# A change to a kernel

A Trainium2 kernel in raw Bass. Each change is traced through the code before it is run; then its result is given, and at the end why.

## The inputs

From the reference program:

~~~python
D_MODEL = 2048
BATCH = 1
SEQ = 512
DEPTH = 1
DEC_BATCH = 8
DEC_SEQ = 1
PAST_LEN = 512
PAGE_SIZE = 128
ATTN_HEADS = 8
ATTN_HEAD_DIM = 128
IDX_HEADS = 16
IDX_HEAD_DIM = 64
TOPK_MAX = 256
Q_BLOCK = 128
RET_HEADS = 8
RET_DK = 128
RET_DV = 128
RET_CHUNK = 128
ROPE_BASE = 10000.0
D_FF = 4 * D_MODEL
EPS = 1e-6
MIX_WIDTH = ATTN_HEADS * ATTN_HEAD_DIM + RET_HEADS * RET_DV
PROJ_SPLITS = (ATTN_HEADS * ATTN_HEAD_DIM, ATTN_HEAD_DIM, ATTN_HEAD_DIM,
               IDX_HEADS * IDX_HEAD_DIM, IDX_HEAD_DIM, IDX_HEADS,
               RET_HEADS * RET_DK, RET_HEADS * RET_DK, RET_HEADS * RET_DV, RET_HEADS * RET_DV)
PROJ_WIDTH = sum(PROJ_SPLITS)
kernel_name = 'dsa_retention_parallel_hybrid_step'
_drawn_inputs = setup_inputs
def setup_inputs(seed: int = 0) -> dict:
    key = jax.random.key(seed)
    ks = jax.random.split(key, 17)
    n_pages = PAST_LEN // PAGE_SIZE
    used = DEC_BATCH * n_pages
    n_pool = used + max(1, used // 4)
    f32 = jnp.float32
    gamma = 1.0 - jnp.exp2(-5.0 - jnp.arange(RET_HEADS, dtype=f32))
    ret_std = jnp.sqrt(1.0 / (1.0 - gamma ** 2)) * (RET_DK ** -0.5)
    page_table = jax.random.permutation(ks[6], n_pool)[:used].reshape(DEC_BATCH, n_pages).astype(jnp.int32)
    return {
        'x_prompt': jax.random.normal(ks[0], (BATCH, SEQ, D_MODEL), f32),
        'x_sample': jax.random.normal(ks[1], (DEC_BATCH, DEC_SEQ, D_MODEL), f32),
        'cache_k': jax.random.normal(ks[2], (n_pool, PAGE_SIZE, ATTN_HEAD_DIM), f32),
        'cache_v': jax.random.normal(ks[3], (n_pool, PAGE_SIZE, ATTN_HEAD_DIM), f32),
        'cache_idx_k': jax.random.normal(ks[4], (n_pool, PAGE_SIZE, IDX_HEAD_DIM), f32),
        'state_ret': jax.random.normal(ks[5], (DEC_BATCH, RET_HEADS, RET_DK, RET_DV), f32) * ret_std[None, :, None, None],
        'page_table': page_table,
        'norm1_g': 1.0 + 0.02 * jax.random.normal(ks[7], (D_MODEL,), f32),
        'w_in': jax.random.normal(ks[8], (D_MODEL, PROJ_WIDTH), f32) * (D_MODEL ** -0.5),
        'idx_k_norm_g': 1.0 + 0.02 * jax.random.normal(ks[9], (IDX_HEAD_DIM,), f32),
        'idx_k_norm_b': 0.02 * jax.random.normal(ks[10], (IDX_HEAD_DIM,), f32),
        'w_out': jax.random.normal(ks[11], (MIX_WIDTH, D_MODEL), f32) * (MIX_WIDTH ** -0.5),
        'norm2_g': 1.0 + 0.02 * jax.random.normal(ks[12], (D_MODEL,), f32),
        'w_up': jax.random.normal(ks[13], (D_MODEL, D_FF), f32) * (D_MODEL ** -0.5),
        'w_down': jax.random.normal(ks[14], (D_FF, D_MODEL), f32) * (D_FF ** -0.5),
        'final_norm_g': 1.0 + 0.02 * jax.random.normal(ks[15], (D_MODEL,), f32),
    }
def setup_inputs(seed=0):
    import zlib
    import numpy as np
    out = dict(_drawn_inputs(seed))
    spreads = {}
    factors = {'norm2_g': 3.364, 'final_norm_g': 2.733}
    for name, (base, spread) in spreads.items():
        noise = np.random.default_rng([zlib.crc32(name.encode()), seed]).standard_normal(out[name].shape)
        drawn = base * np.exp(spread * noise) if base else spread * noise
        out[name] = __import__('jax').numpy.asarray(drawn.astype(out[name].dtype))
    for name, factor in factors.items():
        out[name] = (out[name] * factor).astype(out[name].dtype)
    return out
~~~

## The kernel

This version passes the check below. Parts that the changes do not touch are left out, as marked.

~~~python
from contextlib import ExitStack, contextmanager
import concourse.bass as bass
from concourse import mybir
P = 128
D = 2048
KT = D // P
NP_, NS = 512, 8
T = NP_ + NS
HT = T // 2
QB = NP_ // P
NH = 8
IH, ID = 16, 64
# ... lines 13 to 16 left out
DFF = 4 * D
# ... lines 18 to 23 left out
OFF_QA, OFF_KA, OFF_VA, OFF_QI = 0, 1024, 1152, 1280
# ... lines 25 to 31 left out
UP_GROUPS = DFF // (2 * P)
DOWN_GROUPS = 4
# ... lines 34 to 48 left out
class Chain:
    def __init__(self, eng, sem):
        self.eng, self.sem, self.n, self.at = eng, sem, 0, 0
    def __call__(self, ins):
        ins.then_inc(self.sem, 1)
        self.n += 1
        self.eng.wait_ge(self.sem, self.at + self.n)
    def mark(self, ins):
        ins.then_inc(self.sem, 1)
        self.n += 1
        return self.n
    def wait(self, n):
        self.eng.wait_ge(self.sem, self.at + n)
# ... lines 62 to 69 left out
def build(nc, x_prompt, x_sample, cache_k, cache_v, cache_idx_k, state_ret, page_table, norm1_g, w_in,
# ... lines 71 to 73 left out
    with ctx:
# ... lines 75 to 77 left out
        def sem(name):
            return ctx.enter_context(nc.semaphore(name))
# ... lines 80 to 86 left out
        x_in = at("x_in", M0, [P, QB, D])
# ... lines 88 to 90 left out
        xr = at("xr", R0, [P, KT, T])
# ... lines 92 to 114 left out
        for name, shape, dt, nbytes in (
                ("rb", [P, T], F32, 2080), ("ones", [P, P], F32, 512), ("gcol", [P, 48], F32, 192),
                ("st", [P, 88], F32, 352), ("const", [P, 376], F32, 1504), ("kt", [P, T], F32, 2080),
# ... lines 118 to 123 left out
        rb, ones, gcol, st, const, kt, vtok, vs, kit, wi, am, pt_i = small.values()
# ... lines 125 to 128 left out
        xs_in = at("xs_in", H0, [NS, D])
# ... lines 130 to 182 left out
        out_t = at("out_t", M0, [P, QB, D])
        out_s = at("out_s", HI, [NS, D])
# ... lines 185 to 195 left out
        Z = ctx.enter_context(nc.psum_tensor("psum", [P, 8, 512], F32))
        G, B = Z[:, 0:4, :], Z[:, 4:8, :]
        wsum_p = Z[:, 6:8, :].rearrange("p a n -> p (a n)")
        def pair(p, rows=P):
            return G[0:rows, 2 * p:2 * p + 2, 0:HT]
# ... lines 201 to 229 left out
        def blk_of(g, which):
            i = ("22", "21", "11", "12").index(which)
# ... lines 232 to 235 left out
        def had_block(g, which):
            i = ("22", "21", "11", "12").index(which)
            if is_up(g):
                return (g - 2, i) if g >= 2 else None
            n = 4 * (g - UP_GROUPS) + i
            if n >= DOWN_BLOCKS:
                return UP_GROUPS + (n - DOWN_BLOCKS) // 4, (n - DOWN_BLOCKS) % 4
            return UP_GROUPS - 2 + n // 4, n % 4
        def squares_of(g):
            if g == UP_GROUPS - 1:
                return hb[:, :, :].rearrange("p c n -> p (c n)")
            return Z[:, 0:3, :].rearrange("p a n -> p (a n)")[:, 0:5 * HT]
        def weight_sum(g):
            if g > TAIL_GROUP:
                return wsum_s[:, :]
            return wsum_p
        def flat(x):
            return x.rearrange("p k c -> p (k c)")
        s_raw = [sem(f"weights_loaded_{u}") for u in range(2)]
        s_hi, s_lo, s_used = sem("weights_hi"), sem("weights_lo"), sem("weights_used")
        s_evac = sem("tile_taken")
        s_x = [sem(f"x_loaded_{u}") for u in range(5)]
        (s_cst, s_rot, s_gr, s_lng, s_pt, s_set, s_ssq, s_gt, s_gc, s_xt, s_xr, s_a0h, s_a0, s_spill, s_var, s_sqrt,
         s_diag, s_rbm, s_rbd, s_y, s_yd, s_kvo, s_lnv, s_lns, s_ln, s_kit, s_kitd, s_is, s_rl, s_ic) = (
            sem(n) for n in (
                "consts_loaded", "rotary_loaded", "gains_loaded", "ln_loaded", "pages_listed", "set_up",
                "squares_summed", "gains_turned", "gains_ready", "x_turned", "xr_ready", "a0_hi", "a0_ready", "x_spilled",
                "var_ready", "sqrt_ready", "diag_ready", "rms_spread", "rms_ready", "kv_turned", "kv_taken",
                "kv_stored", "ln_var", "ln_sqrt", "ln_done", "kit_turned", "kit_ready",
                "index_dots", "index_relu", "index_added"))
        (s_pi, s_pk, s_pv, s_qis, s_st, s_sk, s_ss, s_sr, s_sw, s_scs, s_ams, s_qam, s_at, s_ak, s_aq, s_ax,
         s_nms, s_exps, s_ps, s_dg, s_apt, s_so) = (
            sem(n) for n in (
                "ipages_loaded", "kpages_loaded", "vpages_loaded", "sample_iq", "ipages_turned", "sample_ik",
                "sample_dots", "sample_relu", "sample_weighed", "sample_scores", "sample_mask", "sample_q",
                "kpages_turned", "sample_k", "sample_qk", "mask_spread", "sample_max", "sample_exp", "sample_p",
                "own_diag", "sample_p_turned", "sample_o"))
        (s_qc, s_swap, s_rq, s_rk, s_xp, s_xd, s_nm, s_exp, s_pn, s_dh, s_rs, s_rst, s_rso, s_vbd, s_sq,
         s_th, s_hs, s_head) = (
            sem(n) for n in (
                "head_q", "halves_swapped", "ret_q", "ret_k", "head_bank_full", "head_bank_taken", "head_max",
                "head_exp", "head_p", "decay_loaded", "state_loaded", "prompt_state_stored",
                "sample_state_stored", "values_diagonal", "ret_squared", "gate_tanh",
                "ret_sqrt", "head_done"))
        (s_t1h, s_t1p, s_t1, s_xb, s_n2, s_n2m, s_n2v, s_n2s, s_nf, s_nfm, s_nfv, s_nfs, s_yt,
         s_yx, s_ye, s_out, s_rn, s_chain) = (
            sem(n) for n in (
                "mixed_hi", "mixed_lo_pool", "mixed_lo", "x_back", "sum2", "sum2_spread", "var2", "sqrt2",
                "sumf", "sumf_spread", "varf", "sqrtf", "y_scaled", "y_turned",
                "y_taken", "y_stored", "rmsf_ready", "vector_step"))
        s_blk = [sem(f"block_loaded_{u}") for u in range(BLOCKS)]
        s_kept = [sem(f"x_kept_{u}") for u in range(2)]
        s_acc = [sem(f"x_again_{u}") for u in range(4)]
        s_seg = [[sem(f"hidden_loaded_{c}_{s}") for s in range(SLOTS)] for c in range(2)]
        (s_hx, s_th4, s_ths, s_tl4, s_h2, s_t3, s_t2s, s_bh, s_bld, s_blp, s_ld, s_sum, s_ta, s_td, s_rel, s_sqh,
         s_comb, s_hch, s_hcl, s_hid, s_sqf, s_ssq2, s_p7a, s_scl, s_s22, s_sqx, s_end) = (
            sem(n) for n in (
                "h2_scaled", "t4_t1_hi", "t4_t1_summed", "t4_t1_lo", "h2_kept", "t3_ready", "t2_summed", "blocks_hi",
                "blocks_lo", "blocks_lo_pool", "weights_lo_vector", "weights_summed", "taken_scalar", "taken_vector",
                "hidden_rectified", "hidden_squared", "hidden_summed", "hidden_hi", "hidden_lo", "hidden_stored",
                "y_squared", "y_squares_added", "last_product_half",
                "hidden_scaled", "weight_sum_started", "last_x_squared", "last_tiles_done"))
        s_fin = [sem("rows_scaled_vector"), sem("rows_scaled_scalar")]
        block = ctx.enter_context(nc.Block())
        @block.sync
        def _(sp):
            def load_unit(slot, n, src, cols=P):
                if not isinstance(n, int) or n >= 2:
                    sp.wait_ge(s_lo, n - 1)
                sp.dma_start(w_raw[:, slot, :, 0:cols], src.rearrange("(k p) c -> p k c", p=P)).then_inc(s_raw[slot], 16)
            def rows(w, half, col, cols=P):
# ... lines 307 to 316 stand in the diff
            load_unit(1, 3, rows(w_in, 1, OFF_KI, KIWI), KIWI)
            sp.wait_ge(s_pt, 16)
            def qi_unit(i, u):
                load_unit(u % 2, unit_of(TILE_QI) + 4 * i + u, rows(w_in, u % 2, OFF_QI + 256 * i + P * (u // 2)))
            def load_page(j, *caches):
                page = sp.value_load(pt_i[0:1, one(j)])
                for dst, cache, s in caches:
                    sp.dma_start(dst[:, one(j), :], cache[one(page), :, :].rearrange("a p d -> p a d")).then_inc(s, 16)
            qi_unit(0, 0)
            qi_unit(0, 1)
            sp.wait_ge(s_spill, 32)
            sp.wait_ge(s_a0, KT)
            qi_unit(0, 2)
            qi_unit(0, 3)
            with sp.Fori(1, 4) as i:
# ... lines 332 to 337 left out
            with sp.Fori(0, 4) as i:
                for u in range(4):
                    load_unit(u % 2, unit_of(TILE_QA) + 4 * i + u, rows(w_in, u % 2, OFF_QA + 256 * i + P * (u // 2)))
                    for v in range(2):
                        load_page(8 * i + 2 * u + v, (kpages, cache_k, s_pk), (vpages, cache_v, s_pv))
            load_unit(0, unit_of(TILE_VA), rows(w_in, 0, OFF_VA))
            load_unit(1, unit_of(TILE_VA) + 1, rows(w_in, 1, OFF_VA))
            with sp.Fori(0, NH) as i:
                for u in range(8):
                    off = (OFF_VR, OFF_QR, OFF_KR, OFF_GR)[u // 2]
                    load_unit(u % 2, unit_of(TILE_HEAD) + 8 * i + u, rows(w_in, u % 2, off + P * i))
# ... lines 349 to 354 left out
            for n, (t, half) in enumerate(((0, 0), (1, 0), (0, 1), (1, 1))):
                load_unit(n % 2, unit_of(TILE_OUT) + n, rows(w_out, half, P * t))
            def out_units(i):
                for u in range(4):
                    load_unit(u % 2, unit_of(TILE_OUT) + 4 * i + u, rows(w_out, u % 2, 256 * i + P * (u // 2)))
            def load_block(g, which):
# ... lines 361 to 371 left out
                else:
                    c, gg = divmod(g - UP_GROUPS, DOWN_GROUPS)
                    col = 4 * P * gg + 2 * P * nn
# ... lines 375 to 377 left out
            def keep_x(j):
                sp.wait_ge(s_evac, TILE_OUT + 2 * j + 2)
                sp.dma_start(x2_dram[:, 2 * j:2 * j + 2, :], xr[:, 2 * j:2 * j + 2, :]).then_inc(s_kept[j % 2], 16)
# ... lines 381 to 393 left out
            for u, (t, half) in enumerate(((14, 0), (15, 0), (14, 1), (15, 1))):
                load_unit(u % 2, unit_of(TILE_OUT) + 28 + u, rows(w_out, half, P * t))
# ... lines 396 to 417 left out
            def load_x(q):
                sp.dma_start(xr[:, 4 * q:4 * q + 4, :], x2_dram[:, 4 * q:4 * q + 4, :]).then_inc(s_acc[q], 16)
# ... lines 420 to 423 left out
            for g in range(GROUPS):
# ... lines 425 to 449 left out
                if g >= UP_GROUPS:
                    c, gg = divmod(g - UP_GROUPS, DOWN_GROUPS)
                    if c == 0 and gg < 3:
                        load_x(gg + 1)
                    if c + 1 < CHUNKS:
                        for s in (((0, 1), (2, 3), (4, 5), (6,)) if c else ((), (0, 1, 2), (3, 4), (5, 6)))[gg]:
                            load_hidden(c + 1, s)
            for n, (s, count, tb, half) in enumerate(PIECES):
                sp.wait_ge(s_fin[s], count)
                cols = slice(half * D // 2, (half + 1) * D // 2)
                sp.dma_start(y_p[0, tb * P:(tb + 1) * P, cols], out_t[:, tb, cols]).then_inc(s_out, 16)
# ... lines 461 to 464 left out
        def _(pool):
            def low(n, four_i=0, cols=P):
# ... lines 467 to 469 left out
                nc.gpsimd.tensor_tensor(w_lo[:, slot, :, 0:cols], w_raw[:, raw, :, 0:cols],
                                        w_hi[:, slot, :, 0:cols].bitcast(F32), ALU.subtract).then_inc(s_lo, 1)
# ... lines 472 to 475 left out
            for n in range(6):
                low(n, cols=KIWI if n in (2, 3) else P)
# ... lines 478 to 502 left out
        def _(pe):
            def unit(n, slot, hi, lo, out, first, last, k0=0, cols=P, ready=None):
                pe.wait_ge(s_lo, n + 1)
                for k in range(8):
                    if ready:
                        ready(k0 + k)
                    for half in range(2):
                        for part, (w, a) in enumerate(((w_hi, hi), (w_hi, lo), (w_lo, hi))):
                            last_mm = nc.tensor.matmul(
                                out[:, half, :], w[:, slot, k, 0:cols], a[:, k0 + k, half * HT:(half + 1) * HT],
                                start=(first and k == 0 and part == 0), stop=(last and k == 7 and part == 2))
                return last_mm
            def tile(m, m_static, n, base_unit, cols=P, ready=None, between=None):
                out = pair(m_static % 2)[0:cols]
                if m_static >= 2:
                    pe.wait_ge(s_evac, m - 1)
                a = unit(n, base_unit % RING, a_hi, a_lo, out, True, False, 0, cols, ready)
                a.then_inc(s_used, 1)
                if between:
                    between()
                b = unit(n + 1, (base_unit + 1) % RING, a_hi, a_lo, out, False, True, 8, cols, ready)
                b.then_inc(s_used, 1)
            def x_split(k):
                pe.wait_ge(s_a0, k + 1)
            def mixed_split(k):
                if k < NH:
                    pe.wait_ge(s_t1p, k + 1)
                else:
                    pe.wait_ge(s_t1, k + 1 - NH)
            def h2_split(k):
                pe.wait_ge(s_t2, k + 1)
            def turn(out, x, n):
                return nc.tensor.transpose(out, x, ident[0:n, 0:n])
            def mm(out, lhsT, rhs, start=True, stop=True):
                return nc.tensor.matmul(out, lhsT, rhs, start=start, stop=stop, skip_group_check=True)
            pe.wait_ge(s_cst, 16)
            pe.wait_ge(s_x[4], 16)
            for f in range(KT):
                last = turn(G[:, 0, f * NS:(f + 1) * NS], xs_in[:, f * P:(f + 1) * P], NS)
# ... lines 542 to 556 stand in the diff
                    mm(B[:, 0, tb * P:(tb + 1) * P], ones[:, :], rdiag[:, tb, :])
                mm(B[:, 1, 0:NS], ones[0:NS, :], rdiag[0:NS, 4, 0:NS]).then_inc(s_rbm, 1)
            def turn_tokens(src, rows_, m, b):
                pe.wait_ge(s_evac, m + 1)
                for tb in range(QB):
                    last = turn(B[:, b, tb * rows_:(tb + 1) * rows_], src[:, tb * P:(tb + 1) * P], rows_)
                last.then_inc(s_y, 1)
                turn(B[0:NS, b + 1, 0:rows_], src[:, NP_:T], rows_).then_inc(s_y, 1)
            def turn_kiwi():
                pe.wait_ge(s_rbd, 1)
                turn_tokens(kiwi, KIWI, 1, 0)
            def turn_index_keys():
                pe.wait_ge(s_ln, 1)
                pe.wait_ge(s_yd, 4)
                for tb in range(QB):
                    last = turn(B[:, 0, tb * P:(tb + 1) * P], ki_dup[:, tb, :], P)
                last.then_inc(s_kit, 1)
                turn(B[:, 1, 0:NS], ki_dup[0:NS, 4, :], NS)
                turn(B[:, 1, NS:2 * NS], zw[:, :, :].rearrange("b c h -> b (c h)"), NS).then_inc(s_kit, 1)
# ... lines 576 to 599 left out
            for step in range(NS + 2):
                if step < NS:
                    if step >= 2:
                        pe.wait_ge(s_sk, step - 1)
                    for g in range(0, PAGES, 2):
                        last = turn(G[:, step % 2, g // 2 * P:(g // 2 + 1) * P],
                                    ipages[:, PAGES * step + g:PAGES * step + g + 2, :].rearrange("p a d -> p (a d)"), P)
                    last.then_inc(s_st, 1)
                if step >= 2:
                    b = step - 2
                    pe.wait_ge(s_sk, b + 1)
                    for half in range(2):
                        last = mm(G[:, 2 + half, 0:257], qis[:, P * b:P * b + P], kis[:, b % 2, half, :],
# ... lines 613 to 624 left out
            for step in range(NS + 1):
                if step < NS:
                    if step >= 2:
                        pe.wait_ge(s_ak, step - 1)
                    for g in range(PAGES):
                        last = turn(B[:, step % 2, g * P:(g + 1) * P], kpages[:, PAGES * step + g, :], P)
# ... lines 631 to 640 left out
                if step == 2:
                    pe.wait_ge(s_ams, 1)
                    for half in range(2):
                        last = mm(G[0:64, 2 + half, 0:257], expand, score_s[:, 257 * half:257 * half + 257])
                    last.then_inc(s_ax, 1)
            def turn_sample_probs():
                pe.wait_ge(s_ps, 1)
                for g in range(PAGES):
                    last = turn(B[:, 0, g * 64:(g + 1) * 64], p_s[:, g * P:(g + 1) * P], 64)
# ... lines 650 to 662 left out
            with pe.Fori(0, NH) as i:
# ... lines 664 to 670 left out
                def values_and_scores():
# ... lines 672 to 674 left out
                    for k in range(QB):
                        last = turn(B[:, x, k * P:(k + 1) * P], rv[:, k * P:(k + 1) * P], P)
                    last.then_inc(s_xp, 1)
                    turn(B[0:NS, fill(1), 0:P], rv[:, NP_:T], P).then_inc(s_xp, 1)
# ... lines 679 to 682 left out
                def output_and_decay():
# ... lines 684 to 694 left out
                    for k in range(QB):
                        last = turn(B[:, x, k * P:(k + 1) * P], rk[:, k * P:(k + 1) * P], P)
                    last.then_inc(s_xp, 1)
                    turn(B[0:NS, fill(16), 0:P], rk[:, NP_:T], P).then_inc(s_xp, 1)
# ... lines 699 to 702 left out
                for k in range(QB):
                    x = fill(6 + k)
                    for b in range(k, QB):
                        last = turn(B[:, x, (b - k) * P:(b - k + 1) * P],
# ... lines 707 to 728 left out
                for n, cols in enumerate((slice(0, NP_), slice(NP_, T))):
                    pe.wait_ge(s_sq, 2 * i + 1 + n)
                    mm(B[:, fill(22 + n), 0:cols.stop - cols.start], ones[:, :], rv[:, cols]).then_inc(s_xp, 1)
            for n, (t, half) in enumerate(((0, 0), (1, 0), (0, 1), (1, 1))):
# ... lines 733 to 735 left out
                unit(n, n % RING, a_hi, a_lo, pair((TILE_OUT + t) % 2), half == 0, half == 1, 8 * half,
                     ready=mixed_split).then_inc(s_used, 1)
# ... lines 738 to 740 left out
            for n, (t, half) in enumerate(((14, 0), (15, 0), (14, 1), (15, 1))):
# ... lines 742 to 751 left out
            def product(g, s, out, moving_hi, moving_lo, per, start, ready=None, half=0, of=1):
                slot = ring(SLOTS * g + s)
                for k in range(per):
                    if ready:
                        ready(k)
                    at_ = of * k + half
                    for part, (w, a) in enumerate(((w_hi, moving_hi), (w_hi, moving_lo), (w_lo, moving_hi))):
# ... lines 759 to 778 left out
            def block_split(n):
                def ready(k):
                    if k in (0, 7):
                        pe.wait_ge(s_bld, n if k == 0 else n + 3)
                return ready
            def up(g):
                a, x = 3, 4
                for s in range(SLOTS):
# ... lines 787 to 808 left out
                    product(g, s, Z[:, bank, 0:HT], hi, lo, 8, s in (0, 1, 2, 3),
                            ready={0: pair_split, 2: block_split(1), 3: block_split(2), 4: block_split(3)}.get(s)
                            if g == 0 else None).then_inc(s_used, 1)
            def turn_rows(f, b=6):
                pe.wait_ge(s_yt, f + 1)
                for tb in range(QB):
                    turn(Z[:, b, tb * P:(tb + 1) * P], yt[:, f % 4, tb * P:(tb + 1) * P], P)
                turn(Z[0:NS, b + 1, 0:P], yt[:, f % 4, NP_:T], P).then_inc(s_yx, 1)
            def down(g):
                c, gg = divmod(g - UP_GROUPS, DOWN_GROUPS)
                for s in range(SLOTS):
# ... lines 820 to 834 left out
                    if gg == 0:
# ... lines 836 to 844 left out
                    if g > TAIL_GROUP and s < 4:
                        f = 4 * (gg - 1) + s
# ... lines 847 to 860 left out
            for n, x in enumerate((sqe[:, 1, :], sqe[:, 0, :], ssum[:, :])):
# ... lines 862 to 867 left out
                for tb in range(5):
                    tok = slice(tb * P, min(tb * P + P, T))
                    last = mm(Z[0:tok.stop - tok.start, 2, 8 * n + tb:8 * n + tb + 1], x[:, tok], ones[:, 0:1])
            last.then_inc(s_nfm, 1)
            pe.wait_ge(s_ye, KT - 2)
            turn_rows(KT - 1)
        @block.scalar
        def _(act):
            def high(n, four_i=0, cols=P):
                act.wait_ge(s_raw[n % 2], 8 * four_i + 16 * (n // 2 + 1))
                if n >= RING:
                    act.wait_ge(s_used, four_i + n - 3)
                nc.scalar.copy(w_hi[:, n % RING, :, 0:cols], w_raw[:, n % 2, :, 0:cols]).then_inc(s_hi, 1)
            def act_fn(out, in_, fn, **kw):
                return nc.scalar.activation(out, in_, fn, **kw)
# ... lines 883 to 907 stand in the diff
            high(3, cols=KIWI)
            act.dma_start(cs[:, :, :], rotary).then_inc(s_rot, 16)
            for n, g in enumerate((idx_k_norm_g, idx_k_norm_b)):
                act.dma_start(lng[:, n, :], g[None, :].to_broadcast([P, ID])).then_inc(s_lng, 16)
            for n in range(4, 10):
                if n == 6:
                    act.dma_start(xt_dram[:, KT // 2:, :], xr[:, KT // 2:, :]).then_inc(s_spill, 16)
                high(n)
            act.wait_ge(s_yd, 2)
            act.dma_start(k_p[0].rearrange("(k p) d -> p k d", p=P), kout[:, :, :]).then_inc(s_kvo, 16)
            act.dma_start(k_s.rearrange("b o d -> (b o) d"), kout_s[:, :]).then_inc(s_kvo, 16)
            act.wait_ge(s_lnv, 1)
            act_fn(st[:, 10:15], st[:, 5:10], ACT.Sqrt).then_inc(s_lns, 1)
            act.wait_ge(s_ln, 1)
            act.dma_start(ik_p[0].rearrange("(k p) d -> p k d", p=P), ki_dup[:, 0:QB, 0:ID]).then_inc(s_rst, 16)
            act.dma_start(ik_s.rearrange("b o d -> (b o) d"), ki_dup[0:NS, 4, 0:ID]).then_inc(s_rso, 16)
            with act.Fori(0, 3) as i:
                for u in range(4):
                    high(unit_of(TILE_QI) + 6 + u, 4 * i)
            for n in range(unit_of(TILE_QA) + 2, unit_of(TILE_QA) + 4):
                high(n)
            j = 0
            for h in range(IH):
                for b in range(1, QB):
# ... lines 932 to 934 left out
                    act_fn(relu_p[:, j % 2, 0:P * (b + 1)], B[:, j % 4, 0:P * (b + 1)], ACT.Relu).then_inc(s_rl, 1)
                    j += 1
            act.wait_ge(s_ss, NS)
            act_fn(relu_s[:, :, :], G[:, 2:4, 0:257], ACT.Relu).then_inc(s_sr, 1)
            with act.Fori(0, 4) as i:
                for u in range(4):
                    high(unit_of(TILE_QA) + 4 + u, 4 * i)
# ... lines 942 to 948 left out
            act_fn(p_s[:, :], p_s[:, :], ACT.Exp, bias=st[0:64, 42:43], accum_out=st[0:64, 43:44]).then_inc(s_exps, 1)
            for u in range(2):
                high(unit_of(TILE_HEAD) + 2 + u)
# ... lines 952 to 957 left out
            def act_head(i, last=False):
                base, i8 = unit_of(TILE_HEAD) + 4, 8 * i
                def swap(m, p):
                    act.wait_ge(s_used, 2 * m + 2)
                    for low, high_ in ((0, 64), (64, 0)):
                        ins = nc.scalar.copy(halves(t2[low:low + 64, :]), G[high_:high_ + 64, 2 * p:2 * p + 2, 0:HT])
                    ins.then_inc(s_swap, 1)
                high(base, i8)
                high(base + 1, i8)
                for b in range(QB):
                    act.wait_ge(s_nm, 4 * i + b + 1)
                    n = slice(QOFF[b], QOFF[b] + P * (b + 1))
                    act_fn(p_h[:, n], p_h[:, n], ACT.Exp, bias=st[:, 25 + b:26 + b],
                           accum_out=st[:, 29 + b:30 + b]).then_inc(s_exp, 1)
                high(base + 2, i8)
                high(base + 3, i8)
                swap(TILE_HEAD + 1 + 4 * i, (TILE_HEAD + 1) % 2)
                high(base + 4, i8)
                high(base + 5, i8)
                act.wait_ge(s_rq, i + 1)
                swap(TILE_HEAD + 2 + 4 * i, TILE_HEAD % 2)
                high(base + 6, i8)
                high(base + 7, i8)
                act.wait_ge(s_evac, TILE_HEAD + 4 * i + 4)
                act_fn(t2[:, :], rg[:, :], ACT.Tanh, scale=0.5).then_inc(s_th, 1)
# ... lines 983 to 985 left out
                act_fn(rv[:, 0:NP_], ro[:, 0:NP_], ACT.Square).then_inc(s_sq, 1)
                act.wait_ge(s_xd, 24 * i + TAKEN0 + 22)
                act_fn(rv[:, NP_:T], ro[:, NP_:T], ACT.Square).then_inc(s_sq, 1)
# ... lines 989 to 993 left out
                act_fn(rk[:, :], rv[:, :], ACT.Sqrt).then_inc(s_hs, 1)
# ... lines 995 to 1000 left out
            act.dma_start(xr[:, :, :], xt_dram).then_inc(s_xb, 16)
            def h2_pair(j):
                for u in range(2):
# ... lines 1004 to 1006 left out
                    ins = act_fn(hx[:, u, :], xr[:, 2 * j + u, :], ACT.Identity, scale=g2[:, 2 * j + u:2 * j + u + 1])
# ... lines 1008 to 1013 left out
            def h2_kept(j):
# ... lines 1015 to 1020 left out
                for u in range(2):
                    x = xr[:, 2 * j + u, :]
                    ins = act_fn(x, x, ACT.Identity, scale=g2[:, 2 * j + u:2 * j + u + 1])
# ... lines 1024 to 1037 left out
            for j in range(8):
                if j < 7:
                    for u in range(4):
                        high(unit_of(TILE_OUT) + 4 + 4 * j + u)
# ... lines 1042 to 1045 left out
            blocks = xr[:, :, :].rearrange("p (k two) n -> p two k n", two=2)
# ... lines 1047 to 1066 left out
            def rectified(g):
# ... lines 1068 to 1070 left out
                act_fn(squares_of(g)[:, 0:4 * HT], hb[:, 0:4, :].rearrange("p c n -> p (c n)"), ACT.Relu
                       ).then_inc(s_rel, 1)
            def hidden_squared(g):
                act.wait_ge(s_scl, g + 1)
                x = squares_of(g)[:, 0:4 * HT]
                act_fn(hb[:, 4, :], x[:, HT:2 * HT], ACT.Square).then_inc(s_sqh, 1)
                act.wait_ge(s_sqh, 2 * g + 1)
                act_fn(x, x, ACT.Square).then_inc(s_sqh, 1)
# ... lines 1079 to 1093 left out
            def squared(f):
# ... lines 1095 to 1097 left out
                act_fn(sqb[:, f % 2, :], xr[:, f, :], ACT.Square).then_inc(s_sqf, 1)
            def next_slots(g):
# ... lines 1100 to 1104 left out
                if g == 0:
                    act.wait_ge(s_n2v, 1)
                    act_fn(ny[:, :], nv[:, :], ACT.Sqrt).then_inc(s_n2s, 1)
# ... lines 1108 to 1125 left out
            def window(g):
# ... lines 1127 to 1135 left out
                if is_up(g):
                    act.wait_ge(s_used, done(SLOTS * g + 1))
                    act_fn(hb[:, 2:4, :], Z[:, 4:6, 0:HT], ACT.Identity, scale=-1.0).then_inc(s_ta, 1)
# ... lines 1139 to 1166 left out
            act_fn(sqe[:, 0, :], xr[:, KT - 2, :], ACT.Square).then_inc(s_sqf, 1)
            rows_of(KT - 2, 4)
            act.wait_ge(s_nfv, 1)
            act_fn(st[:, 75:80], st[:, 70:75], ACT.Sqrt).then_inc(s_nfs, 1)
# ... lines 1171 to 1173 left out
            for s, _, tb, half in PIECES:
                if s == 1:
                    x = out_t[:, tb, half * D // 2:(half + 1) * D // 2]
                    act_fn(x, x, ACT.Identity, scale=st[:, 75 + tb:76 + tb]).then_inc(s_fin[1], 1)
            act_fn(out_s[:, :], out_s[:, :], ACT.Identity, scale=st[0:NS, 79:80]).then_inc(s_fin[1], 1)
        @block.vector
        def _(dve):
            v = nc.vector
            step = Chain(dve, s_chain)
            def newton(y, var, t, done=None):
                step(v.reciprocal(y, y))
                step(v.tensor_tensor(t, var, y, ALU.mult))
                step(v.tensor_tensor(t, t, y, ALU.mult))
                step(v.tensor_scalar(t, t, -0.5, 1.5, ALU.mult, ALU.add))
                ins = v.tensor_tensor(y, y, t, ALU.mult)
                if done:
                    ins.then_inc(done, 1)
                else:
                    step(ins)
            step(v.memset(ones[:, :], 1.0))
            v.memset(st[:, :], 1.0).then_inc(s_set, 1)
            dve.wait_ge(s_xt, 1)
# ... lines 1196 to 1208 stand in the diff
            dve.wait_ge(s_ssq, 10)
            step(v.tensor_tensor(st[:, 5:10], st[:, 0:5], st[:, 5:10], ALU.add))
            v.tensor_scalar(st[:, 5:10], st[:, 5:10], 1.0 / D, EPS, ALU.mult, ALU.add).then_inc(s_var, 1)
            dve.wait_ge(s_sqrt, 1)
            newton(st[:, 10:15], st[:, 5:10], st[:, 15:20])
            dve.wait_ge(s_cst, 16)
            for tb in range(5):
                last = v.tensor_scalar(rdiag[:, tb, :], ident, st[:, 10 + tb:11 + tb], None, ALU.mult)
            last.then_inc(s_diag, 1)
            dve.wait_ge(s_rbm, 1)
            v.tensor_copy(rb[:, 0:NP_], B[:, 0, :])
            v.tensor_copy(rb[:, NP_:T], B[:, 1, 0:NS]).then_inc(s_rbd, 1)
            dve.wait_ge(s_rbd, 1)
            def scaled(out, m, p, rows_=P):
                dve.wait_ge(s_used, 2 * m + 2)
# ... lines 1224 to 1241 left out
            ki, mu, var, y5, t5 = ki5[:, :, 0:ID], st[:, 20:25], st[:, 5:10], st[:, 10:15], st[:, 15:20]
# ... lines 1243 to 1288 left out
            for rows_ in (slice(0, ID), slice(ID, P)):
# ... lines 1290 to 1308 left out
            for b in range(NS):
# ... lines 1310 to 1312 left out
                v.tensor_copy(kis[0:ID, b % 2, 0, 0:256], G[0:ID, b % 2, 0:256])
                v.tensor_copy(kis[ID:P, b % 2, 1, 0:256], G[ID:P, b % 2, 0:256])
# ... lines 1315 to 1331 left out
            with step.loop(4, 4 * 4 * 2) as i:
                def take(*blocks):
                    done = {}
                    for r in range(TOPK // 8 // 4):
                        for find in (True, False):
                            for n, scores in enumerate(blocks):
                                m8 = st[0:scores.shape[0], 48 + 8 * n:56 + 8 * n]
                                if n in done:
                                    step.wait(done[n])
                                    v.tensor_copy(st[:, 65 + n:66 + n], st[:, 64:65])
# ... lines 1342 to 1344 left out
                    v.tensor_copy(st[:, 66:67], st[:, 64:65])
# ... lines 1346 to 1359 left out
            step(v.tensor_copy(halves(am_s[:, :]), G[0:64, 2:4, 0:257]))
# ... lines 1361 to 1363 left out
            v.tensor_reduce(st[0:64, 42:43], p_s[:, :], X, ALU.max, negate=True).then_inc(s_nms, 1)
            dve.wait_ge(s_exps, 1)
            step(v.reciprocal(st[0:64, 44:45], st[0:64, 43:44]))
            v.tensor_scalar(p_s[:, :], p_s[:, :], st[0:64, 44:45], None, ALU.mult).then_inc(s_ps, 1)
# ... lines 1368 to 1391 left out
            with step.loop(NH, 14) as i:
# ... lines 1393 to 1396 left out
                def rotate(out, m, p, s_out, nth, c):
                    dve.wait_ge(s_used, 2 * m + 2)
                    dve.wait_ge(s_swap, 2 * i + nth)
# ... lines 1400 to 1405 left out
                v.tensor_copy(st[:, 37:41], zeta[:, :, one(i)].rearrange("p k o -> p (k o)"))
                step(v.tensor_copy(st[:, 41:42], gamma[:, one(i)]))
# ... lines 1408 to 1411 left out
                for b in range(QB):
                    n = slice(QOFF[b], QOFF[b] + P * (b + 1))
# ... lines 1414 to 1418 left out
                    v.tensor_reduce(st[:, 25 + b:26 + b], p_h[:, n], X, ALU.max, negate=True).then_inc(s_nm, 1)
                for b in range(QB):
                    n = slice(QOFF[b], QOFF[b] + P * (b + 1))
                    dve.wait_ge(s_exp, 4 * i + b + 1)
                    step(v.reciprocal(st[:, 33 + b:34 + b], st[:, 29 + b:30 + b]))
                    last = v.tensor_scalar(p_h[:, n], p_h[:, n], st[:, 33 + b:34 + b], None, ALU.mult)
# ... lines 1425 to 1437 left out
                v.tensor_tensor(ktok[:, :, :], B[:, full(15), :].rearrange("p (k d) -> p k d", d=P),
                                st[:, 37:41].unsqueeze(2).to_broadcast([P, QB, P]), ALU.mult).then_inc(s_xd, 1)
# ... lines 1440 to 1444 left out
                for j in range(2):
                    r4 = rs[:, 4 * j:4 * j + 4, :]
                    v.scalar_tensor_tensor(out=r4, in0=r4, scalar=st[:, 41:42],
# ... lines 1448 to 1452 left out
                for n, cols in enumerate((slice(0, NP_), slice(NP_, T))):
                    v.tensor_scalar(rv[:, cols], B[:, full(22 + n), 0:cols.stop - cols.start], 1.0 / P, EPS,
# ... lines 1455 to 1498 left out
            def add_out(t):
# ... lines 1500 to 1506 left out
                xt = xr[:, t, :]
                v.tensor_tensor(halves(xt), pair((TILE_OUT + t) % 2), halves(xt), ALU.add).then_inc(s_evac, 1)
            def add_square(t):
                xt = xr[:, t, :]
# ... lines 1511 to 1526 left out
            def t3_of_pair(j):
                dve.wait_ge(s_h2, j + 1)
                v.tensor_tensor(xr[:, 2 * j, HT:T], xr[:, 2 * j + 1, HT:T], xr[:, 2 * j, HT:T], ALU.subtract
# ... lines 1530 to 1537 left out
            blocks, lows = (x[:, :, :].rearrange("p (k two) n -> p two k n", two=2) for x in (xr, x_lo))
# ... lines 1539 to 1547 left out
            def last_square():
                xt = xr[:, KT - 1, :]
# ... lines 1550 to 1567 left out
            def take_a3(g):
# ... lines 1569 to 1575 left out
                gg = (g - UP_GROUPS) % DOWN_GROUPS
                x = xr[:, 4 * gg + 2:4 * gg + 4, :].rearrange("p q (h n) -> p q h n", h=2)
                dve.wait_ge(s_td, taken_dve(g, "Y"))
                v.tensor_tensor(x, x, Z[:, 0:2, 0:HT].unsqueeze(2).to_broadcast([P, 2, 2, HT]), ALU.subtract
                                ).then_inc(s_td, 1)
            def take_xy(g):
                dve.wait_ge(s_used, done(SLOTS * g + 5))
                if is_up(g):
                    dve.wait_ge(s_ta, taken_act(g, "A2"))
                    x = hb[:, 0:2, :]
                    v.tensor_tensor(x, x, Z[:, 4:6, 0:HT], ALU.add).then_inc(s_td, 1)
                    return
                gg = (g - UP_GROUPS) % DOWN_GROUPS
                x = xr[:, 4 * gg:4 * gg + 2, :].rearrange("p q (h n) -> p (q h) n", h=2)
                dve.wait_ge(s_td, taken_dve(g, "A2"))
                v.tensor_tensor(x, x, Z[:, 2:6, 0:HT], ALU.add).then_inc(s_td, 1)
            def take_y(g):
                gg = (g - UP_GROUPS) % DOWN_GROUPS
                dve.wait_ge(s_used, done(SLOTS * g + 1))
                dve.wait_ge(s_acc[gg], 16)
                x = xr[:, 4 * gg + 2:4 * gg + 4, :].rearrange("p q (h n) -> p (q h) n", h=2)
                v.tensor_tensor(x, x, Z[:, 2:6, 0:HT], ALU.subtract).then_inc(s_td, 1)
            def take_a(g, nth):
                gg = (g - UP_GROUPS) % DOWN_GROUPS
                dve.wait_ge(s_used, done(SLOTS * g + (2, 4)[nth]))
                x = xr[:, 4 * gg:4 * gg + 2, nth * HT:(nth + 1) * HT]
                v.tensor_tensor(x, x, Z[:, 0:2, 0:HT], ALU.add).then_inc(s_td, 1)
            def hidden_scaled(g):
                dve.wait_ge(s_rel, g + 1)
                x = squares_of(g)[:, 0:4 * HT].rearrange("p (q n) -> p q n", q=2)
                v.tensor_tensor(x, x, rb[:, :].unsqueeze(1).to_broadcast([P, 2, T]), ALU.mult).then_inc(s_scl, 1)
            def hidden_sums(g):
                h = squares_of(g).rearrange("p (c n) -> p c n", c=5)
                dve.wait_ge(s_sqh, 2 * g + 2)
                v.tensor_tensor(ht[:, 0, :], h[:, 3, :], hb[:, 4, :], ALU.subtract)
                step(v.tensor_tensor(h[:, 1, :], h[:, 0, :], hb[:, 4, :], ALU.subtract))
                step(v.scalar_tensor_tensor(out=ht[:, 1, :], in0=h[:, 0, :], scalar=-1.0, in1=ht[:, 0, :],
                                            op0=ALU.mult, op1=ALU.subtract))
# ... lines 1614 to 1622 left out
            def finished(f):
                if f >= 4:
                    dve.wait_ge(s_yx, f - 3)
                v.tensor_scalar(yt[:, f % 4, :], xr[:, f, :], gf[:, f:f + 1], None, ALU.mult).then_inc(s_yt, 1)
# ... lines 1627 to 1634 left out
            def window(g):
# ... lines 1636 to 1663 left out
                if g == 0:
                    block_low(lows[:, 0, :, HT:T], blocks[:, 0, :, HT:T], t3_hi[:, :, :], 8)
                    dve.wait_ge(s_n2m, 1)
                    v.tensor_scalar(halves(nv[:, :]), Z[:, 0:2, 0:HT], 1.0 / D, EPS, ALU.mult, ALU.add
# ... lines 1668 to 1711 left out
            for q, f in enumerate((KT - 2, KT - 1)):
                x = xr[:, f, :].rearrange("p (h n) -> p h n", h=2)
# ... lines 1714 to 1719 left out
            v.tensor_tensor(sqe[:, 1, :], xr[:, KT - 1, :], xr[:, KT - 1, :], ALU.mult).then_inc(s_nf, 1)
# ... lines 1721 to 1727 left out
            parts = ((st[:, 70:74], slice(0, P), 0, 4), (st[0:NS, 74:75], slice(0, NS), 4, 5))
            for n in range(3):
                for var, rows_, c0, c1 in parts:
                    x = Z[rows_, 2, 8 * n + c0:8 * n + c1]
                    if n == 0:
                        ins = v.tensor_scalar(var, x, 1.0 / D, EPS, ALU.mult, ALU.add)
                    else:
                        ins = v.scalar_tensor_tensor(out=var, in0=x, scalar=1.0 / D, in1=var,
# ... lines 1736 to 1740 left out
            newton(st[:, 75:80], st[:, 70:75], st[:, 80:85], s_rn)
            dve.wait_ge(s_rn, 1)
            dve.wait_ge(s_ye, KT)
            for s, _, tb, half in PIECES:
                if s == 0:
                    x = out_t[:, tb, half * D // 2:(half + 1) * D // 2]
                    v.tensor_scalar(x, x, st[:, 75 + tb:76 + tb], None, ALU.mult).then_inc(s_fin[0], 1)
_INS = ['x_prompt', 'x_sample', 'cache_k', 'cache_v', 'cache_idx_k', 'state_ret', 'page_table', 'norm1_g', 'w_in',
# ... lines 1749 to 1773 left out
def kernel(**inputs):
# ... lines 1775 to 1786 left out
    for i, shape in enumerate(_OUTS):
# ... lines 1788 to 1791 left out
~~~

## The check

Each version is built for the chip and then run in the instruction-level simulator with its race detector on. The run must end, and the outputs must be finite and agree with the reference within bounds. A version can fail by a data race, a semaphore race, a deadlock, NaN or inf, wrong values, a read of memory that it has not written, or a refusal by the build. The simulator fills memory that was never written with NaN and refuses most reads of bytes that still belong to an earlier tile. The race detector takes semaphore waits and drains, with what follows from them, as order. Queue order serves between TensorE's matmuls and transposes, except in the row-tile case below; on another engine it does not order a compute instruction's write after an earlier compute instruction's read, whatever the distance. It also counts as data races, when nothing orders them, two engines on one PSUM bank and 32-partition quadrant, reads included; two matmuls from different row tiles of one tiling mode into one bank and quadrant; and two Pool instructions in which different Q7 cores both read or both write the same 16 partitions, the cores being counted from each operand's start partition. A wait on an engine's compute instruction covers its earlier compute instructions. Most reads of SBUF or PSUM bytes last written under another tensor's name are refused, padding included.

## Change 1, to the kernel above

~~~diff
--- before.py
+++ after.py
@@ -307,10 +307,12 @@
                 return w[half * 1024:half * 1024 + 1024, bass.ds(col, cols)]
             sp.dma_start(const[:, :], shapes_const).then_inc(s_cst, 16)
             sp.dma_start(xs_in[:, :], x_sample.rearrange("b o d -> (b o) d")).then_inc(s_x[4], 16)
-            for tb in range(QB):
-                if tb == QB - 1:
-                    load_unit(0, 0, rows(w_in, 0, OFF_KA))
-                sp.dma_start(x_in[:, tb, :], x_prompt[0, tb * P:(tb + 1) * P, :]).then_inc(s_x[tb], 16)
+            for half in range(2):
+                cols = slice(half * D // 2, (half + 1) * D // 2)
+                for tb in range(QB):
+                    if half == 0 and tb == QB - 1:
+                        load_unit(0, 0, rows(w_in, 0, OFF_KA))
+                    sp.dma_start(x_in[:, tb, cols], x_prompt[0, tb * P:(tb + 1) * P, cols]).then_inc(s_x[tb], 16)
             load_unit(1, 1, rows(w_in, 1, OFF_KA))
             sp.dma_start(pt_i[:, :], page_table.rearrange("b j -> (b j)")[None, :]).then_inc(s_pt, 16)
             load_unit(0, 2, rows(w_in, 0, OFF_KI, KIWI), KIWI)
@@ -542,15 +544,23 @@
             last.then_inc(s_xt, 1)
             pe.wait_ge(s_gr, 48)
             turn(G[:, 1, 0:48], graw[:, :], 48).then_inc(s_gt, 1)
+            def turn_x(half, tb):
+                pe.wait_ge(s_x[tb], 16 * half + 16)
+                for q in range(2 * half, 2 * half + 2):
+                    e = 8 * half + 2 * tb + q % 2
+                    if e >= 4:
+                        pe.wait_ge(s_xr, e - 2)
+                    for r in range(4):
+                        last = turn(B[:, e % 4, r * P:(r + 1) * P], x_in[:, tb, (4 * q + r) * P:(4 * q + r + 1) * P], P)
+                    last.then_inc(s_xt, 1)
             for tb in range(QB):
-                pe.wait_ge(s_x[tb], 16)
-                for q in range(4):
-                    if tb:
-                        pe.wait_ge(s_xr, 4 * tb + q - 2)
-                    for r in range(4):
-                        last = turn(B[:, q, r * P:(r + 1) * P], x_in[:, tb, (4 * q + r) * P:(4 * q + r + 1) * P], P)
-                    last.then_inc(s_xt, 1)
-            tile(0, 0, 0, 0, ready=x_split)
+                turn_x(0, tb)
+            turn_x(1, 0)
+            def x_split_and_turns(k):
+                if k in (1, 3, 5):
+                    turn_x(1, (k + 1) // 2)
+                x_split(k)
+            tile(0, 0, 0, 0, ready=x_split_and_turns)
             def spread_rms():
                 pe.wait_ge(s_diag, 1)
                 for tb in range(QB):
@@ -883,25 +893,31 @@
             for n, g in enumerate((norm1_g, norm2_g, final_norm_g)):
                 act.dma_start(graw[16 * n:16 * n + 16, :], g.rearrange("(k p) -> k p", p=P)).then_inc(s_gr, 16)
             act.wait_ge(s_set, 1)
-            for nth, tb in enumerate((4, 0, 1, 2, 3)):
-                act.wait_ge(s_x[tb], 16)
+            def token_squares(nth, tb, half):
+                act.wait_ge(s_x[tb], 16 if tb == 4 else 16 * half + 16)
+                if nth:
+                    act.wait_ge(s_ssq, nth)
                 n = NS if tb == 4 else P
-                for half in range(2):
-                    if nth or half:
-                        act.wait_ge(s_ssq, 2 * nth + half)
-                    x = (xs_in[:, :] if tb == 4 else x_in[:, tb, :])[:, half * 1024:(half + 1) * 1024]
-                    act_fn(G[0:n, 2:4, :].rearrange("p a b -> p (a b)"), x, ACT.Square,
-                           accum_out=st[0:n, 5 * half + tb:5 * half + tb + 1]).then_inc(s_ssq, 1)
-                if tb == 2:
-                    high(0)
+                x = (xs_in[:, :] if tb == 4 else x_in[:, tb, :])[:, half * 1024:(half + 1) * 1024]
+                act_fn(B[0:n, 2:4, :].rearrange("p a b -> p (a b)") if nth > 5 else
+                       G[0:n, 2:4, :].rearrange("p a b -> p (a b)"), x, ACT.Square,
+                       accum_out=st[0:n, 5 * half + tb:5 * half + tb + 1]).then_inc(s_ssq, 1)
+            token_squares(0, 4, 0)
+            token_squares(1, 4, 1)
+            for tb in range(QB - 1):
+                token_squares(2 + tb, tb, 0)
+            high(0)
+            token_squares(5, 3, 0)
             act.wait_ge(s_gc, 1)
             for f in range(KT):
-                if f == 2:
+                if f == 6:
                     high(1)
                 if f == KT // 2:
                     act.dma_start(xt_dram[:, 0:KT // 2, :], xr[:, 0:KT // 2, :]).then_inc(s_spill, 16)
-                act.wait_ge(s_xr, 4 * (QB - 1) + f // 4 + 2)
+                act.wait_ge(s_xr, 8 * (f // 8) + f // 4 % 2 + 8)
                 act_fn(a_hi[:, f, :], xr[:, f, :], ACT.Identity, scale=g1[:, f:f + 1]).then_inc(s_a0h, 1)
+            for tb in range(QB):
+                token_squares(6 + tb, tb, 1)
             high(2, cols=KIWI)
             act.wait_ge(s_var, 1)
             act_fn(st[:, 10:15], st[:, 5:10], ACT.Sqrt).then_inc(s_sqrt, 1)
@@ -1196,13 +1212,19 @@
             v.tensor_copy(xr[:, :, NP_:T], G[:, 0, 0:KT * NS].rearrange("p (f n) -> p f n", n=NS)).then_inc(s_xr, 1)
             dve.wait_ge(s_gt, 1)
             v.tensor_copy(gcol[:, :], G[:, 1, 0:48]).then_inc(s_gc, 1)
-            for tb in range(QB):
-                for q in range(4):
-                    dve.wait_ge(s_xt, 4 * tb + q + 2)
-                    v.tensor_copy(xr[:, 4 * q:4 * q + 4, tb * P:(tb + 1) * P],
-                                  B[:, q, :].rearrange("p (f n) -> p f n", n=P)).then_inc(s_xr, 1)
+            def x_turned(e):
+                half, tb, q = e // 8, e % 8 // 2, e // 8 * 2 + e % 2
+                dve.wait_ge(s_xt, e + 2)
+                v.tensor_copy(xr[:, 4 * q:4 * q + 4, tb * P:(tb + 1) * P],
+                              B[:, e % 4, :].rearrange("p (f n) -> p f n", n=P)).then_inc(s_xr, 1)
+            for e in range(8):
+                x_turned(e)
             dve.wait_ge(s_gc, 1)
             for f in range(KT):
+                if f in (1, 2, 3, 5):
+                    e = 8 + 2 * (1, 2, 3, 5).index(f)
+                    x_turned(e)
+                    x_turned(e + 1)
                 dve.wait_ge(s_a0h, f + 1)
                 v.scalar_tensor_tensor(out=a_lo[:, f, :], in0=xr[:, f, :], scalar=g1[:, f:f + 1],
                                        in1=a_hi[:, f, :].bitcast(F32), op0=ALU.mult, op1=ALU.subtract).then_inc(s_a0, 1)
~~~

### Trace

1. The hunks, in order.
- SP: the load of `x_in[:, tb, :]` becomes two DMAs per `tb`, columns 0:1024 and 1024:2048, both `.then_inc(s_x[tb], 16)`; weight unit 0 is issued before half 0 of `tb` 3.
- PE: new `turn_x(half, tb)` waits `s_x[tb] >= 16*half+16` and `s_xr >= e-2`, writes bank `B[:, e % 4]`, increments `s_xt`; halves (1,1), (1,2), (1,3) are placed inside tile 0 by `x_split_and_turns`.
- ACT: `token_squares` reordered; `nth` 0 to 5 write `G[:, 2:4]`, `nth` 6 to 9 write `B[:, 2:4]` after the `a_hi` loop; `high(1)` moves to `f == 6`; the `s_xr` wait becomes `8*(f//8) + f//4 % 2 + 8`.
- DVE: `x_turned(e)` copies `B[:, e % 4]` into `xr`; `e` 8 to 15 are placed in the `a_lo` loop at `f` 1, 2, 3, 5.

2. The increments on `s_x[tb]`. SP issues, in order: half 0 of `tb` 0, 1, 2; `load_unit(0, 0, ...)`; half 0 of `tb` 3; half 1 of `tb` 0, 1, 2, 3. `load_unit` waits only when `n >= 2`, so unit 0 adds no wait. No `sp.wait_ge` stands anywhere between the half-0 DMA and the half-1 DMA of one `tb`. Each `s_x[tb]`, `tb` 0 to 3, therefore has two DMAs in flight, total 32.

3. The waits on `s_x[tb]`. PE `turn_x(0, 0)` has `pe.wait_ge(s_x[0], 16)` and then transposes `x_in[:, 0, 0:128]` through `x_in[:, 0, 896:1024]`. ACT `token_squares(2, 0, 0)` has `act.wait_ge(s_x[0], 16)` and reads columns 0:1024. Does 16 mean that half 0 has landed? The Trainium skill, "DMA: Bandwidth & Descriptors", states that each of the 16 engines of a 128-partition DMA adds its own +1, that HWDGE completion is not FIFO per issuing engine, and that two DMAs in flight on one semaphore let a wait for 16 pass on a mix of both. So 16 can be reached by, say, 9 from half 0 and 7 from half 1, or by half 1 as a whole. Nothing orders the half-1 increment after these waits. The wait for 16 can be met by different increments, for all four `tb`, on two engines. The waits for 32 need both DMAs and are sound. `s_x[4]` has one DMA and `16 if tb == 4` is exact.

4. PE bank reuse against DVE. `s_xt`: sample turn gives 1, turn `e` gives `e + 2`. `s_xr`: sample copy gives 1, copy `e` gives `e + 2`. PE order of `e`: `turn_x(0, tb)` gives 0,1 / 2,3 / 4,5 / 6,7; `turn_x(1, 0)` 8,9; k=1 gives `tb` 1, 10,11; k=3 gives 12,13; k=5 gives 14,15. That is ascending, so `dve.wait_ge(s_xt, e + 2)` names turn `e`. Turn `e >= 4` overwrites bank `e % 4`, last read by copy `e-4`, whose count is `e - 2`: `pe.wait_ge(s_xr, e - 2)` matches, for e=4 (2), e=9 (7), e=15 (13).

5. Index agreement. PE: `e = 8*half + 2*tb + q % 2`. DVE inverts: e=5 gives tb 2, q 1; e=8 gives tb 0, q 2; e=15 gives tb 3, q 3. PE at half 1, tb 3, q 3 gives 8+6+1 = 15. Same columns, same `xr` rows 4q:4q+4.

6. The `a_hi` wait on `s_xr`. f 0..3 waits 8, which is copy e=6 (tb 3, q 0), covering e 0, 2, 4 before it on DVE. f 4..7 waits 9 (e=7). f 8..11 waits 16 (e=14, tb 3, q 2); f 12..15 waits 17 (e=15). Every token block of row `f` is copied, and the sample columns are covered by count 1. The spill `xr[:, 0:8, :]` at f=8 follows the wait for 9 at f=7; the second spill follows the wait for 17.

7. A cycle among PE, DVE and ACT? `ready` is called with k 0..7 in unit 0 and 8..15 in unit 1, so each inserted turn runs once.
- `turn_x(1, 0)` needs `s_xr` 6, 7: from the first DVE loop.
- DVE f=0 needs `s_a0h` 1; ACT f=0 needs `s_xr` 8 and has passed `high(0)` (`s_raw[0] >= 16`) and `token_squares(5, 3, 0)`. Both reachable.
- PE unit 0 needs `s_lo >= 1`, which rests on `high(0)`; k=0 needs `s_a0 >= 1`; k=1 turns e=10, 11 with `s_xr` 8, 9.
- DVE f=1 copies e=8, 9 (`s_xt` 10, 11), then `a_lo[1]`. DVE f=2 copies e=10, 11, turned at k=1 ahead of `x_split(1)`, then `a_lo[2]`.
- PE k=3 turns 12, 13 with `s_xr` 10, 11 before `x_split(3)`; DVE f=3 copies them, then gives `s_a0` 4.
- PE k=5 turns 14, 15 with `s_xr` 12, 13; DVE f=5 copies them; `s_xr` reaches 17.
- ACT f=8 passes; `high(1)` at f=6 feeds unit 1.
Every wait has a producer that runs earlier in the chain; no deadlock.

8. Transposes inside the accumulation of tile 0. Tile 0 writes `pair(0)`, banks 0 and 1; the transposes write banks 4 to 7. The Trainium skill, "PSUM — Partial Sum Buffer", limits a `first_mm` clear to the bank of the output, so the open group in banks 0 and 1 keeps its bits.

9. Squares 0 to 5 into `G[:, 2:4]` against tile 1, which writes `pair(1)`, banks 2 and 3. Tile 1 follows tile 0 on PE; tile 0 waits `s_a0`, which follows `s_a0h`, an ACT instruction after `token_squares(5, ...)`. A wait on it covers the earlier squares. Closed by `x_split`.

10. Squares 6 to 9 into `B[:, 2:4]`, banks 6 and 7. The last DVE readers are copies e=14 and e=15; ACT waited `s_xr >= 17` at f=12, and those copies followed the PE turns. Later PE writes into `B`: `spread_rms` waits `s_diag`, which follows `dve.wait_ge(s_ssq, 10)`, and writes banks 4, 5; `turn_kiwi` waits `s_rbd`, later still. The order of PE calls after tile 0 is in left-out lines. Successive squares are chained by `act.wait_ge(s_ssq, nth)`, the count ends at 10, and `st` columns 0..9 are each written once; `5*half + tb` is unchanged.

11. The later last read of `x_in`. Squares 6 to 9 now read `x_in` after the `a_hi` loop. What else lives at `M0`, and who writes it first, is in left-out lines. SP's printed guard is `s_spill >= 32` and `s_a0 >= KT`; the second spill DMA is issued by ACT without a wait on `s_ssq` next to it, but ACT passed `s_var`, which follows `s_ssq >= 10`. That order holds.

12. Weighing. The bank reuse, indices, counts and interleaving close on printed lines. The fault of step 3 is structural: on every schedule the waits `s_x[tb] >= 16` on PE and ACT have two unordered DMA increments that can meet them. It is met at the first `turn_x(0, 0)`, ahead of any read of `x_in`; a data race on `x_in` would be its consequence and ranks second. The forecast is a semaphore race on `s_x[0]`.

Verdict before the run: it fails with a semaphore race (chance of passing: 6 in 100).

### Result

The version failed with a semaphore race.

~~~text
SemaphoreRace: Activation (I-18343) waits for semaphore $106 x_loaded_0 >= 16, which can be met by SP (I-168) (incremented it to 16) and also by SP (I-173) (incremented it to 32): on hardware the wait may pass after either.
~~~

## Trying a fix

Step 3 found it: `x_loaded_0` is `s_x[0]`, ACT's wait for 16 is `token_squares(2, 0, 0)`, and SP I-168 and I-173 are its half-0 and half-1 DMAs. Each half-1 increment must follow half 0's full 16; an SP wait supplies this for all four `tb`, without more semaphores.

~~~diff
--- before.py
+++ after.py
@@ -313,4 +313,6 @@
                     if half == 0 and tb == QB - 1:
                         load_unit(0, 0, rows(w_in, 0, OFF_KA))
+                    if half:
+                        sp.wait_ge(s_x[tb], 16)
                     sp.dma_start(x_in[:, tb, cols], x_prompt[0, tb * P:(tb + 1) * P, cols]).then_inc(s_x[tb], 16)
             load_unit(1, 1, rows(w_in, 1, OFF_KA))
~~~

Before half 1 of a `tb` is issued, SP sees 16 on `s_x[tb]`, which only half 0 can have supplied. PE's and ACT's waits for 16 then mean half 0, and those for 32 mean both. The new waits rest only on DMAs already issued, so they add no deadlock, and no count changes. The remaining risk is a second fault that the first hid, most likely in a left-out user of `M0` or of banks 6 and 7. Chance of passing: 88 in 100.

The patched version passed the check.

The run confirms that the four SP waits, one per `tb`, end the semaphore race and that no second fault shows; nothing was run on a chip. The patch cures the fault with more order than needed: each half 1, and SP's later loads with it, waits for half 0 to land. That overlap is given up; the rest of the change stands. "must follow half 0's full 16" holds only while both halves share `s_x[tb]`, and even then it would serve to order half 1's increments after both engines' waits for 16.

## Why change 1 failed

The rule is from the Trainium skill, "DMA: Bandwidth & Descriptors": each engine adds its own +1, so two DMAs in flight on one semaphore can fill a count of 16 together. That page reports stale partitions from this on trn2, so a chip could be harmed too (not run). Before the change each of these semaphores had one DMA in the printed code, so 16 meant that load alone.

The trace in hindsight. The forecast was right, by the real cause. Steps 2 and 3 decided it. One clause of step 3 goes too far for the chip: 16 cannot be reached "by half 1 as a whole". Both halves use the same 16 engines, and by that page an engine's increment lands only after every earlier write from that engine, so half 1's +1 comes after half 0's on each. The mix of both halves remains possible, and it is enough for the fault. Step 12 says "It is met at the first `turn_x(0, 0)`"; the message names the Activation wait on the same semaphore. Steps 10 and 11 rested in part on left-out lines: the PE order after tile 0, and what else lives at `M0`. The patched version keeps the interleaving, the bank reuse and the squares into `B[:, 2:4]` unchanged and passes, which settles those doubts for the check. The second-ranked race on `x_in` goes with the SP wait before each half 1.

To carry over. When one load is split into several DMAs issued without a wait between them, check that no consumer waits for a partial count on a shared semaphore: each DMA in flight needs its own semaphore, or the wait must name the full total, or the next DMA must be ordered after the first has completed, as by a wait of the issuer, or after the consumers' waits for the partial count.
